# A gated token-mixing block, then a Mamba-2 state-space block, final RMS norm

A Trainium2 kernel in Tile, and a series of changes to it. Each change is traced through the code, then its result is given.

The kernel takes 1024 tokens of width 1024 through two residual blocks, and `split` divides each large matmul operand into an F32R high and low part so that `mm3` can form the product from three matmuls. `Block` replaces the eight products of a 2x2 block multiplication by seven, with the token combinations "S1" to "S4" held in `HS` or `H2` and the weight combinations built in `prep`. Intermediates such as `v_d`, `y_d`, `z_d` and `g_d` go through DRAM tiles, and the state-space part interleaves `proj_steps` of one group with `ssd_steps` of the group before. All SBUF tiles outside `cst` come from tags with a fixed number of slots, among them sixteen `s8`, six `q4` and three `k2`, and the PSUM accumulators use three `acc2` slots and two `sm` slots. Dependencies tracked on each tile order the engines and the DMAs, and a tile's slot returns after its last access.

## The inputs

The reference program's inputs, by name, type and shape:

~~~text
x: float32 [1, 1024, 1024]
norm_w: float32 [2, 1024]
final_norm_w: float32 [1024]
a_w_in: float32 [1, 1024, 6144]
a_ln_w: float32 [1, 2048]
a_ln_b: float32 [1, 2048]
a_w_s: float32 [1, 8, 128, 128]
a_b_s: float32 [1, 8, 128]
a_w_out: float32 [1, 2048, 1024]
b_w_in: float32 [1, 1024, 6176]
b_conv_w: float32 [1, 4, 4096]
b_conv_b: float32 [1, 4096]
b_dt_bias: float32 [1, 32]
b_a_log: float32 [1, 32]
b_d_skip: float32 [1, 32]
b_norm_w: float32 [1, 2048]
b_w_out: float32 [1, 2048, 1024]
~~~

## The kernel

This version passes the check below.

~~~python
from contextlib import ExitStack
import concourse.bass as bass
import concourse.tile as tile
from concourse import mybir
from concourse.masks import make_identity
from concourse._compat import with_exitstack
F32 = mybir.dt.float32
F32R = mybir.dt.float32r
AF = mybir.ActivationFunctionType
ALU = mybir.AluOpType
PSUM = bass.MemoryType.PSUM
DRAM = bass.MemoryType.DRAM
P = 128
T = 1024
D = 1024
DI = 2048
NT = T // P
KD = D // P
KI = DI // P
G = 8
NH = 32
NORM_EPS = 1e-6
LN_EPS = 1e-5
ACC2 = 3
@with_exitstack
def kernel_body(
    ctx: ExitStack,
    tc: tile.TileContext,
    x: bass.AP,
    norm_w: bass.AP,
    final_norm_w: bass.AP,
    a_w_in: bass.AP,
    a_ln_w: bass.AP,
    a_ln_b: bass.AP,
    a_w_s: bass.AP,
    a_b_s: bass.AP,
    a_w_out: bass.AP,
    b_w_in: bass.AP,
    b_conv_w: bass.AP,
    b_conv_b: bass.AP,
    b_dt_bias: bass.AP,
    b_a_log: bass.AP,
    b_d_skip: bass.AP,
    b_norm_w: bass.AP,
    b_w_out: bass.AP,
    out: bass.AP,
):
    nc = tc.nc
    x = x[0]
    out = out[0]
    a_w_in, a_w_out = a_w_in[0], a_w_out[0]
    b_w_in, b_w_out = b_w_in[0], b_w_out[0]
    cst = ctx.enter_context(tc.tile_pool(name="cst", bufs=1))
    sb = ctx.enter_context(tc.tile_pool(name="sb", bufs=1))
    ps = ctx.enter_context(tc.tile_pool(name="ps", bufs=1, space=PSUM))
    dr = ctx.enter_context(tc.tile_pool(name="dr", bufs=1, space=DRAM))
    def s8(shape, name, dt=F32):
        return sb.tile(shape, dt, name=name, tag="s8", bufs=16)
    def q4(shape, name):
        return sb.tile(shape, F32, name=name, tag="q4", bufs=6)
    def k2(shape, name, dt=F32):
        return sb.tile(shape, dt, name=name, tag="k2", bufs=3)
    def k1(shape, name):
        return sb.tile(shape, F32, name=name, tag="k1", bufs=3)
    def tiny(shape, name):
        return sb.tile(shape, F32, name=name, tag="tiny", bufs=8)
    def wr(shape, name="wr"):
        return sb.tile(shape, F32, name=name, tag="wr", bufs=4)
    def wh(shape):
        return sb.tile(shape, F32R, name="wh", tag="wh", bufs=3)
    def wl(shape):
        return sb.tile(shape, F32R, name="wl", tag="wl", bufs=3)
    def acc2(name):
        return ps.tile([P, 2, 512], F32, name=name, tag="acc2", bufs=ACC2)
    def sm(name):
        return ps.tile([P, 512], F32, name=name, tag="sm", bufs=8 - 2 * ACC2)
    def split(hi, lo, src):
        nc.scalar.copy(out=hi, in_=src)
        nc.vector.tensor_tensor(out=lo, in0=src, in1=hi.bitcast(F32), op=ALU.subtract)
    def load_w(srcs, kt, name):
        n = sum(s.shape[1] for s in srcs)
        raw = wr([P, kt, n])
        o = 0
        for s in srcs:
            w = s.shape[1]
            nc.sync.dma_start(out=raw[:, :, o:o + w], in_=s.rearrange("(k p) n -> p k n", p=P))
            o += w
        hi, lo = wh([P, kt, n]), wl([P, kt, n])
        split(hi, lo, raw)
        return hi, lo
    def mm3(o, l, r, start, stop):
        nc.tensor.matmul(out=o, lhsT=l[0], rhs=r[0], start=start, stop=False)
        nc.tensor.matmul(out=o, lhsT=l[0], rhs=r[1], start=False, stop=False)
        nc.tensor.matmul(out=o, lhsT=l[1], rhs=r[0], start=False, stop=stop)
    def rsqrt(dst, src, scale, eps, n, rows=P):
        v = tiny([P, 8], "rv")[:rows, :n]
        r = tiny([P, 8], "rr")[:rows, :n]
        u = tiny([P, 8], "ru")[:rows, :n]
        nc.vector.tensor_scalar(v, src, scale, eps, ALU.mult, ALU.add)
        nc.gpsimd.tensor_tensor(r, v, mhalf[:rows, :n], ALU.pow)
        nc.vector.tensor_tensor(u, r, r, ALU.mult)
        nc.vector.tensor_tensor(u, u, v, ALU.mult)
        nc.vector.tensor_scalar(u, u, -0.5, 1.5, ALU.mult, ALU.add)
        nc.vector.tensor_tensor(dst, r, u, ALU.mult)
    ident = cst.tile([P, P], F32, name="ident")
    make_identity(nc, ident)
    ones = cst.tile([P, P], F32, name="ones")
    nc.vector.memset(ones, 1.0)
    mask = cst.tile([P, P], F32, name="mask")
    nc.gpsimd.affine_select(out=mask, in_=ones, pattern=[[1, P]], compare_op=ALU.is_ge,
                            fill=0.0, base=0, channel_multiplier=-1)
    mhalf = cst.tile([P, 8], F32, name="mhalf")
    nc.vector.memset(mhalf, -0.5)
    def put_tokens(H, t, row, f, f0, s3):
        th, tt = t // 4, t % 4
        sl = slice(tt * P, (tt + 1) * P)
        def put(name, src):
            hi, lo = H[name]
            split(hi[:, :, sl], lo[:, :, sl], src)
        for kh in range(2):
            tp = sm("tp")
            for k in range(4):
                nc.tensor.transpose(out=tp[:, k * P:(k + 1) * P],
                                    in_=row[:, (kh * 4 + k) * P:(kh * 4 + k + 1) * P], identity=ident)
            nc.scalar.copy(out=f[:, kh], in_=tp.rearrange("p (k t) -> p k t", k=4))
        if th == 0:
            put("A11", f[:, 0])
            put("A12", f[:, 1])
        else:
            put("A22", f[:, 1])
            PT = nc.gpsimd.tensor_tensor
            PT(out=f[:, 1], in0=f[:, 0], in1=f[:, 1], op=ALU.add)
            PT(out=s3, in0=f0[:, 0], in1=f[:, 0], op=ALU.subtract)
            nc.vector.tensor_tensor(out=f0[:, 0], in0=f[:, 1], in1=f0[:, 0], op=ALU.subtract)
            put("S2", f0[:, 0])
            PT(out=f0[:, 1], in0=f0[:, 1], in1=f0[:, 0], op=ALU.subtract)
            put("S3", s3)
            put("S1", f[:, 1])
            put("S4", f0[:, 1])
    def new_H(names):
        return {n: (s8([P, 4, 512], "hh", F32R), s8([P, 4, 512], "hl", F32R)) for n in names}
    nwb = [k2([P, 512], "nwb") for _ in range(2)]
    xr = x.rearrange("(c p) d -> c p d", p=P)
    HS = new_H(("A11", "A12", "A22", "S1", "S2", "S3", "S4"))
    class Block:
        def __init__(self, H, W, token_major, done, eng=nc.vector):
            self.H, self.W, self.token_major, self.done, self.eng = H, W, token_major, done, eng
            self.b, self.Y, self.acc = {}, {}, {}
        def load(self, kh, j):
            r = wr([P, 4, 256])
            nc.sync.dma_start(out=r, in_=self.W(kh, j).rearrange("(k p) n -> p k n", p=P))
            self.b[kh, j] = r
        def prep(self, n):
            b, TT = self.b, self.eng.tensor_tensor
            if n == 1:
                src = b[0, 0]
            elif n == 2:
                src = b[1, 0]
            elif n == 4:
                self.t1 = q4([P, 4, 256], "t1")
                self.t2 = q4([P, 4, 256], "t2")
                TT(out=self.t1, in0=b[0, 1], in1=b[0, 0], op=ALU.subtract)
                TT(out=self.t2, in0=b[1, 1], in1=self.t1, op=ALU.subtract)
                TT(out=b[1, 0], in0=self.t2, in1=b[1, 0], op=ALU.subtract)
                src = b[1, 0]
            elif n == 6:
                src = self.t2
            elif n == 7:
                TT(out=b[0, 1], in0=b[1, 1], in1=b[0, 1], op=ALU.subtract)
                src = b[0, 1]
            elif n == 5:
                src = self.t1
            else:
                src = b[1, 1]
            h_, l_ = wh([P, 4, 256]), wl([P, 4, 256])
            split(h_, l_, src)
            self.Y[n] = (h_, l_)
        def mm(self, n, i):
            Xh, Xl = self.H[("A11", "A12", "S4", "A22", "S1", "S2", "S3")[n - 1]]
            Y = self.Y[n]
            if n not in self.acc:
                self.acc[n] = acc2("acc")
            acc = self.acc[n][:, i]
            if self.token_major:
                for j in range(2):
                    s = slice((2 * i + j) * P, (2 * i + j + 1) * P)
                    for k in range(4):
                        mm3(acc[:, j * 256:(j + 1) * 256], [Xh[:, k, s], Xl[:, k, s]], [y_[:, k, :] for y_ in Y],
                            k == 0, k == 3)
            else:
                m = slice(i * P, (i + 1) * P)
                for k in range(4):
                    mm3(acc, [y_[:, k, m] for y_ in Y], [Xh[:, k, :], Xl[:, k, :]], k == 0, k == 3)
            self.post(n, i, acc)
        def post(self, n, i, a):
            TT = nc.vector.tensor_tensor
            if n == 1:
                if i == 0:
                    self.u2 = q4([P, 2, 512], "u2")
                nc.scalar.copy(out=self.u2[:, i], in_=a)
            elif n == 2:
                self.done("C11", i, a, self.u2[:, i])
            elif n == 6:
                TT(out=self.u2[:, i], in0=a, in1=self.u2[:, i], op=ALU.add)
            elif n == 7:
                if i == 0:
                    self.u3 = q4([P, 2, 512], "u3")
                TT(out=self.u3[:, i], in0=a, in1=self.u2[:, i], op=ALU.add)
                self.done("C21", i, self.acc[4][:, i], self.u3[:, i])
            elif n == 5:
                TT(out=self.u2[:, i], in0=a, in1=self.u2[:, i], op=ALU.add)
                self.done("C22", i, a, self.u3[:, i])
            elif n == 3:
                self.done("C12", i, a, self.u2[:, i])
        def run(self):
            for kh, j in ((0, 0), (1, 0), (0, 1), (1, 1)):
                self.load(kh, j)
            for n in (1, 2, 4, 6, 7, 5, 3):
                self.prep(n)
                for i in range(2):
                    self.mm(n, i)
    v_d = [dr.tile([P, NT, 256], F32, name=f"v_d{g}") for g in range(G)]
    stats = cst.tile([P, NT, G, 6], F32, name="stats")
    def v_block(gp, eng=nc.vector):
        def done(name, i, a, b):
            th, j = int(name[1]) - 1, int(name[2]) - 1
            g = 2 * gp + j
            vt = k2([P, 2, 256], "vt")
            vf = vt.rearrange("p a b -> p (a b)")
            if name == "C21":
                nc.vector.tensor_tensor(out=vf, in0=b, in1=a, op=ALU.subtract)
            else:
                nc.vector.tensor_tensor(out=vf, in0=a, in1=b, op=ALU.add)
            t0 = th * 4 + 2 * i
            for q in range(2):
                nc.vector.bn_stats(out=stats[:, t0 + q, g, :], in_=vt[:, q, :])
            nc.sync.dma_start(out=v_d[g][:, t0:t0 + 2, :], in_=vt)
        def W(kh, j):
            c = 2 * DI + (2 * gp + j) * 256
            return a_w_in[kh * 512:(kh + 1) * 512, c:c + 256]
        return Block(HS, W, True, done, eng)
    blk0 = v_block(0, nc.gpsimd)
    F = {}
    def tokens(ts_, rows):
        ss = tiny([P, 8], "ss")
        n = len(ts_)
        for i in range(n):
            junk = acc2("junk").rearrange("p a b -> p (a b)")
            nc.scalar.activation(junk, rows[i], AF.Square, accum_out=ss[:, i:i + 1])
        rs = tiny([P, 8], "rs")
        rsqrt(rs[:, 0:n], ss[:, 0:n], 1.0 / D, NORM_EPS, n)
        for i, t in enumerate(ts_):
            for kh in range(2):
                xh = rows[i][:, kh * 512:(kh + 1) * 512]
                nc.vector.scalar_tensor_tensor(xh, xh, rs[:, i:i + 1], nwb[kh], ALU.mult, ALU.mult)
            F[t] = rows[i].rearrange("p (h k t) -> p h k t", h=2, k=4)
            put_tokens(HS, t, rows[i], F[t], F.get(t - 4), F[t][:, 0])
    xps = []
    for pr in range(2):
        xp = s8([P, 2, D], "xp")
        xps.append(xp)
        for j in range(2):
            nc.sync.dma_start(out=xp[:, j, :], in_=xr[2 * pr + j])
        if pr == 0:
            for h in range(2):
                nc.sync.dma_start(out=nwb[h], in_=norm_w[0, h * 512:(h + 1) * 512].partition_broadcast(P))
        blk0.load(pr, 0)
    blk0.load(0, 1)
    blk0.load(1, 1)
    for pr in range(2):
        tokens([2 * pr, 2 * pr + 1], [xps[pr][:, 0, :], xps[pr][:, 1, :]])
        blk0.prep(pr + 1)
    for i in range(2):
        blk0.mm(1, i)
        blk0.mm(2, i)
    blk0.prep(4)
    for t in range(4, 8):
        xrow = q4([P, D], "xrow")
        nc.sync.dma_start(out=xrow, in_=xr[t])
        tokens([t], [xrow])
    for n in (4, 6, 7, 5, 3):
        if n != 4:
            blk0.prep(n)
        for i in range(2):
            blk0.mm(n, i)
    prow = k2([P, P], "prow")
    nc.sync.dma_start(out=prow, in_=b_conv_w[0].rearrange("k (c p) -> (k c) p", p=P))
    prow2 = k2([P, P], "prow2")
    for o, ap in ((0, a_ln_w), (16, a_ln_b), (32, b_norm_w), (48, b_conv_b)):
        n = ap.shape[1] // P
        nc.sync.dma_start(out=prow2[o:o + n, :], in_=ap[0].rearrange("(c p) -> c p", p=P))
    tp = sm("tp")
    nc.tensor.transpose(out=tp[:, 0:P], in_=prow, identity=ident)
    nc.tensor.transpose(out=tp[:, P:P + 80], in_=prow2[:80, :], identity=ident[:80, :80])
    par = cst.tile([P, 208], F32, name="par")
    nc.scalar.copy(out=par, in_=tp[:, 0:208])
    convw = lambda k, c: par[:, k * 32 + c:k * 32 + c + 1]
    lnw = lambda c: par[:, 128 + c:129 + c]
    lnb = lambda c: par[:, 144 + c:145 + c]
    bnw = lambda c: par[:, 160 + c:161 + c]
    convb = lambda c: par[:, 176 + c:177 + c]
    for gp in range(G // 2):
        if gp:
            v_block(gp).run()
        if gp == 1:
            ws = q4([P, G, P], "ws")
            nc.sync.dma_start(out=ws, in_=a_w_s[0].rearrange("g t s -> t g s"))
            nc.gpsimd.affine_select(out=ws, in_=ws, pattern=[[0, G], [-1, P]], compare_op=ALU.is_ge,
                                    fill=0.0, base=0, channel_multiplier=1)
            bsb = q4([P, G, P], "bsb")
            nc.sync.dma_start(out=bsb, in_=a_b_s[0].rearrange("g t -> (g t)").partition_broadcast(P))
            wcT_d = dr.tile([P, G, P], F32, name="wcT_d")
            addb_d = dr.tile([P, G, 2, P], F32, name="addb_d")
            for h in range(2):
                tp = sm("tp")
                for k in range(4):
                    nc.tensor.transpose(out=tp[:, k * P:(k + 1) * P], in_=ws[:, h * 4 + k, :], identity=ident)
                wc = k2([P, 4, P], "wc")
                nc.scalar.copy(out=wc, in_=tp.rearrange("p (k t) -> p k t", k=4))
                nc.sync.dma_start(out=wcT_d[:, 4 * h:4 * h + 4, :], in_=wc)
                tp = sm("tp")
                nc.tensor.matmul(out=tp, lhsT=ones, rhs=wc, start=True, stop=True)
                ab = q4([P, 4, 2, P], "ab")
                for k in range(4):
                    g = h * 4 + k
                    for m in range(2):
                        nc.vector.scalar_tensor_tensor(ab[:, k, m, :], tp[:, k * P:(k + 1) * P], lnb(2 * g + m),
                                                       bsb[:, g, :], ALU.mult, ALU.add)
                nc.sync.dma_start(out=addb_d[:, 4 * h:4 * h + 4], in_=ab)
    mv = cst.tile([P, NT, 2], F32, name="mv")
    for t in range(NT):
        nc.vector.bn_aggr(out=mv[:, t, :], in_=stats[:, t])
    vr = cst.tile([P, NT], F32, name="vr")
    rsqrt(vr, mv[:, :, 1], 1.0, LN_EPS, NT)
    y_d = []
    for g in range(G):
        v = s8([P, NT, 256], "v")
        nc.sync.dma_start(out=v, in_=v_d[g])
        mw = sb.tile([P, 3, P], F32, name="mw", tag="mw", bufs=1)
        nc.sync.dma_start(out=mw[:, 0, :], in_=wcT_d[:, g, :])
        nc.sync.dma_start(out=mw[:, 1:3, :], in_=addb_d[:, g])
        for t in range(NT):
            nc.vector.tensor_scalar(v[:, t, :], v[:, t, :], mv[:, t, 0:1], vr[:, t:t + 1],
                                    ALU.subtract, ALU.mult)
        y = s8([P, 2, T], "y")
        def done_zu(name, i, a, b):
            th, j = int(name[1]) - 1, int(name[2]) - 1
            ym = y[:, i, th * 512:(th + 1) * 512]
            TT = nc.vector.tensor_tensor
            if j == 0:
                if name == "C11":
                    TT(out=ym, in0=a, in1=b, op=ALU.add)
                else:
                    TT(out=ym, in0=b, in1=a, op=ALU.subtract)
                nc.scalar.activation(ym, ym, AF.Silu)
            else:
                TT(out=b, in0=a, in1=b, op=ALU.add)
                TT(out=ym, in0=b, in1=ym, op=ALU.mult)
        Block(HS, lambda kh, j: a_w_in[kh * 512:(kh + 1) * 512, j * DI + g * 256:j * DI + (g + 1) * 256],
              False, done_zu).run()
        for m in range(2):
            c = g * 2 + m
            for th in range(2):
                mx = sm("mx")
                for q in range(4):
                    nc.tensor.matmul(out=mx[:, q * P:(q + 1) * P], lhsT=v[:, th * 4 + q, m * P:(m + 1) * P],
                                     rhs=mw[:, 0, :], start=True, stop=True)
                tmp = k2([P, 4, P], "mxs")
                nc.vector.scalar_tensor_tensor(
                    tmp, mx.rearrange("p (a b) -> p a b", a=4), lnw(c),
                    mw[:, 1 + m, :].unsqueeze(1).broadcast_to([P, 4, P]), ALU.mult, ALU.add)
                yv = y[:, m, th * 512:(th + 1) * 512].rearrange("p (a b) -> p a b", a=4)
                nc.vector.tensor_tensor(out=yv, in0=tmp, in1=yv, op=ALU.mult)
        yd = dr.tile([P, 2, T], F32, name=f"y_d{g}")
        y_d.append(yd)
        nc.sync.dma_start(out=yd, in_=y)
    class Out:
        def __init__(self, src, w, scale, res, stage):
            self.src, self.w, self.scale, self.res, self.stage = src, w, scale, res, stage
            self.R, self.rows, self.ss, self.acc = {}, {}, {}, {}
        def prep(self, th, g):
            j = g % 2
            if j == 0:
                self.raw = s8([P, 4, 512], "yraw")
                self.R[th, g // 2] = (s8([P, 4, 512], "yh", F32R), s8([P, 4, 512], "yl", F32R))
            raw = self.raw[:, 2 * j:2 * j + 2, :]
            nc.sync.dma_start(out=raw, in_=self.src[g][:, :, th * 512:(th + 1) * 512])
            if self.scale is not None:
                self.scale(raw, g, th)
            hi, lo = self.R[th, g // 2]
            split(hi[:, 2 * j:2 * j + 2, :], lo[:, 2 * j:2 * j + 2, :], raw)
        def step(self, th, nb, g):
            if g == 0:
                self.acc[th, nb] = [acc2("ao") for _ in range(2)]
            acc = self.acc[th, nb]
            W = load_w([self.w[g * 256:(g + 1) * 256, nb * 512:(nb + 1) * 512]], 2, "wo")
            for tt in range(4):
                for k in range(2):
                    kk = 2 * (g % 2) + k
                    l = [m[:, kk, tt * P:(tt + 1) * P] for m in self.R[th, g // 2]]
                    mm3(acc[tt // 2][:, tt % 2, :], l, [m[:, k, :] for m in W], g == 0 and k == 0,
                        g == G - 1 and k == 1)
        def evac(self, th, nb):
            acc = self.acc.pop((th, nb))
            for tt in range(4):
                if nb == 0:
                    self.rows[th, tt] = q4([P, D], "row")
                    self.ss[th, tt] = tiny([P, 8], "ss")
                cl = slice(nb * 512, (nb + 1) * 512)
                r = self.rows[th, tt][:, cl]
                xs = k2([P, 512], "res")
                nc.sync.dma_start(out=xs, in_=self.res(th * 4 + tt)[:, cl])
                nc.vector.tensor_tensor(out=r, in0=acc[tt // 2][:, tt % 2, :], in1=xs, op=ALU.add)
                junk = sb.tile([P, 512], mybir.dt.bfloat16, name="junk", tag="k1", bufs=3)
                nc.scalar.activation(junk, r, AF.Square, accum_out=self.ss[th, tt][:, nb:nb + 1])
                if self.stage is not None:
                    st = k2([P, 512], "stage")
                    nc.scalar.copy(out=st, in_=r)
                    nc.sync.dma_start(out=self.stage[th * 4 + tt][:, cl], in_=st)
        def rstd(self, th, tt):
            ss = self.ss.pop((th, tt))
            nc.vector.tensor_tensor(out=ss[:, 2:3], in0=ss[:, 0:1], in1=ss[:, 1:2], op=ALU.add)
            rsqrt(ss[:, 3:4], ss[:, 2:3], 1.0 / D, NORM_EPS, 1)
            return ss[:, 3:4]
    h1_d = [dr.tile([P, D], F32, name=f"h1_d{t}") for t in range(NT)]
    nwb = q4([P, D], "nwb")
    nc.sync.dma_start(out=nwb, in_=norm_w[1, :].partition_broadcast(P))
    ao = Out(y_d, a_w_out, None, lambda t: xr[t], h1_d)
    H2 = {}
    def finish_a(th, tt):
        row = ao.rows.pop((th, tt))
        nc.vector.scalar_tensor_tensor(row, row, ao.rstd(th, tt), nwb, ALU.mult, ALU.mult)
        if tt == 0:
            H2.update(new_H(("A11", "A12") if th == 0 else ("A22", "S1", "S2", "S3", "S4")))
        if th == 0:
            if tt % 2 == 0:
                F2[tt // 2] = s8([P, 2, 2, 4, P], "f2")
            put_tokens(H2, tt, row, F2[tt // 2][:, tt % 2], None, None)
        else:
            f = row.rearrange("p (h k t) -> p h k t", h=2, k=4)
            put_tokens(H2, 4 + tt, row, f, F2[tt // 2][:, tt % 2], k2([P, 4, P], "s3"))
            nc.sync.dma_start(out=f21_d[:, :, tt * P:(tt + 1) * P], in_=f[:, 0])
    F2 = {}
    f21_d = dr.tile([P, 4, 512], F32, name="f21_d")
    for g in range(G):
        ao.prep(0, g)
        ao.step(0, 0, g)
    ao.evac(0, 0)
    for g in range(G):
        ao.step(0, 1, g)
        if g % 2:
            ao.prep(1, g - 1)
            ao.prep(1, g)
    ao.evac(0, 1)
    for g in range(G):
        ao.step(1, 0, g)
        if g % 2 == 0:
            finish_a(0, g // 2)
    ao.evac(1, 0)
    for g in range(G):
        ao.step(1, 1, g)
    ao.evac(1, 1)
    hv = cst.tile([P, 4], F32, name="hv")
    nc.sync.dma_start(out=hv[0:32, 0:1], in_=b_dt_bias[0].rearrange("(h o) -> h o", o=1))
    for q in range(4):
        nc.sync.dma_start(out=hv[q * 32:(q + 1) * 32, 1:2], in_=b_a_log[0].rearrange("(h o) -> h o", o=1))
    dsk = cst.tile([P, 16], F32, name="dsk")
    dskv = b_d_skip[0].rearrange("(c f) -> f c", f=2)
    for f in range(2):
        nc.sync.dma_start(out=dsk[f * 64:(f + 1) * 64, :], in_=dskv[f].partition_broadcast(64))
    nA = hv[:, 2:3]
    nc.scalar.activation(nA, hv[:, 1:2], AF.Exp)
    nc.vector.tensor_scalar(nA, nA, -1.0, None, ALU.mult)
    c0 = DI + DI + 2048
    raw = wr([P, 8, 32])
    nc.sync.dma_start(out=raw, in_=b_w_in[:, c0:c0 + 32].rearrange("(k p) n -> p k n", p=P))
    wdh, wdl = wh([P, 8, 32]), wl([P, 8, 32])
    split(wdh, wdl, raw)
    dtr = cst.tile([P, 256], F32, name="dtr")
    z_d = [dr.tile([P, 2, T], F32, name=f"z_d{g}") for g in range(G)]
    def z_block(b, eng=nc.vector):
        def done(name, i, a, u):
            th, j = int(name[1]) - 1, int(name[2]) - 1
            zt = k2([P, 512], "zt")
            if name == "C21":
                nc.vector.tensor_tensor(out=zt, in0=u, in1=a, op=ALU.subtract)
            else:
                nc.vector.tensor_tensor(out=zt, in0=a, in1=u, op=ALU.add)
            nc.scalar.activation(zt, zt, AF.Silu)
            nc.sync.dma_start(out=z_d[2 * b + j][:, i, th * 512:(th + 1) * 512], in_=zt)
        return Block(H2, lambda kh, j: b_w_in[kh * 512:(kh + 1) * 512, (2 * b + j) * 256:(2 * b + j + 1) * 256],
                     False, done, eng)
    def dt_mm(th):
        pd = sm("pd")
        for k in range(8):
            mm3(pd[0:32, :], [m[:, k, :] for m in (wdh, wdl)],
                [m[:, k % 4, :] for m in H2[f"A{th + 1}{k // 4 + 1}"]], k == 0, k == 7)
        for j in range(2):
            q = th * 2 + j
            nc.scalar.activation(dtr[q * 32:(q + 1) * 32, :], pd[0:32, j * 256:(j + 1) * 256], AF.Identity,
                                 bias=hv[0:32, 0:1])
    zb = [z_block(b) for b in range(4)]
    dt_mm(0)
    for kh, j in ((0, 0), (1, 0), (0, 1), (1, 1)):
        zb[0].load(kh, j)
    for n in (1, 2):
        zb[0].prep(n)
        for i in range(2):
            zb[0].mm(n, i)
        for i in range(2):
            finish_a(1, 2 * (n - 1) + i)
    for n in (4, 6, 7, 5, 3):
        zb[0].prep(n)
        for i in range(2):
            zb[0].mm(n, i)
    for b in range(1, 4):
        zb[b].run()
    raw = s8([P, 4, 512], "f21")
    nc.sync.dma_start(out=raw, in_=f21_d)
    H2.update(new_H(("A21",)))
    split(*H2["A21"], raw)
    dt_mm(1)
    dtw = s8([P, 6, 256], "dtw")
    e_, s_, s2, p_ = (dtw[:, i, :] for i in range(4))
    V = nc.vector
    V.scalar_tensor_tensor(e_, dtr, -1.0, dtr, ALU.mult, ALU.min)
    nc.scalar.activation(e_, e_, AF.Exp)
    V.tensor_scalar(s_, e_, 2.0, None, ALU.add)
    V.reciprocal(s_, s_)
    V.tensor_tensor(s_, s_, e_, ALU.mult)
    V.tensor_tensor(s2, s_, s_, ALU.mult)
    V.tensor_scalar(p_, s2, 1.0 / 17, None, ALU.mult)
    for k in range(7, 0, -1):
        V.scalar_tensor_tensor(p_, p_, 1.0 / (2 * k + 1), s2, ALU.add, ALU.mult)
    V.scalar_tensor_tensor(p_, p_, 1.0, s_, ALU.add, ALU.mult)
    V.tensor_scalar(s2, dtr, 0.0, None, ALU.max)
    dt = dtr
    V.scalar_tensor_tensor(dt, p_, 2.0, s2, ALU.mult, ALU.add)
    cs = dtw[:, 4, :]
    dA = dtw[:, 0, :]
    V.tensor_scalar(dA, dt, nA, None, ALU.mult)
    for j in range(2):
        V.tensor_tensor_scan(cs[:, j * P:(j + 1) * P], ones, dA[:, j * P:(j + 1) * P], 0.0, ALU.mult, ALU.add)
    ecs = dtw[:, 1, :]
    nc.scalar.activation(ecs, cs, AF.Exp)
    dte = dtw[:, 2, :]
    for j in range(2):
        V.tensor_scalar(dte[:, j * P:(j + 1) * P], cs[:, j * P:(j + 1) * P], cs[:, j * P + P - 1:j * P + P], -1.0,
                        ALU.subtract, ALU.mult)
    nc.scalar.activation(dte, dte, AF.Exp)
    cs_d = dr.tile([8, NH, P], F32, name="cs_d")
    ecs_d = dr.tile([8, NH, P], F32, name="ecs_d")
    dec_d = dr.tile([8, NH], F32, name="dec_d")
    for q in range(4):
        rs_ = slice(q * 32, (q + 1) * 32)
        for sc, src in ((cs_d, cs), (ecs_d, ecs)):
            nc.sync.dma_start(out=sc[2 * q:2 * q + 2].rearrange("c h l -> h c l"),
                              in_=src[rs_, :].rearrange("h (c l) -> h c l", c=2))
        for j in range(2):
            nc.sync.dma_start(out=dec_d[2 * q + j].rearrange("(h o) -> h o", o=1),
                              in_=ecs[rs_, j * P + P - 1:j * P + P])
    tk = s8([P, 2048], "tk")
    tok = tk[:, 0:768].rearrange("p (v c r) -> p v c r", v=3, c=2)
    decb = tk[:, 768:1024]
    for i, src in enumerate((dt, dte, cs)):
        tp = sm("tp")
        for j in range(2):
            nc.tensor.transpose(out=tp[:, j * P:(j + 1) * P], in_=src[:, j * P:(j + 1) * P], identity=ident)
        nc.scalar.copy(out=tok[:, i], in_=tp[:, 0:256].rearrange("p (c r) -> p c r", c=2))
    nc.sync.dma_start(out=decb, in_=dec_d.rearrange("c h -> (c h)").partition_broadcast(P))
    def tokc(v, c, g):
        q, j = c // 2, c % 2
        return tok[:, v, j, q * 32 + 4 * g:q * 32 + 4 * g + 4]
    def proj_steps(g, st):
        X = s8([P, 2, T], "X")
        BC = s8([P, 2, T], "BC")
        st.update(X=X, BC=BC)
        for kind, cols in (("x", (DI + g * 256, DI + g * 256 + 128)),
                           ("bc", (2 * DI + g * P, 2 * DI + 1024 + g * P))):
            def srcs(kh):
                r = slice(kh * 512, (kh + 1) * 512)
                if kind == "bc":
                    return [b_w_in[r, c:c + P] for c in cols]
                return [b_w_in[r, cols[0]:cols[0] + 256]]
            W = [load_w(srcs(kh), 4, "wb") for kh in range(2)]
            acc = [acc2("ab") for _ in range(2)]
            for kh in range(2):
                for m in range(2):
                    for th in range(2):
                        for k in range(4):
                            l = [w[:, k, m * P:(m + 1) * P] for w in W[kh]]
                            r = [h_[:, k, :] for h_ in H2[f"A{th + 1}{kh + 1}"]]
                            mm3(acc[m][:, th, :], l, r, kh == 0 and k == 0, kh == 1 and k == 3)
                        yield
            for m in range(2):
                a = acc[m].rearrange("p a b -> p (a b)")
                dst = (X if kind == "x" else BC)[:, m, :]
                ch = (cols[m] - DI) // P
                nc.scalar.activation(dst, a, AF.Identity, scale=convw(3, ch), bias=convb(ch))
                for s in range(1, 4):
                    V.scalar_tensor_tensor(dst[:, s:], a[:, :T - s], convw(3 - s, ch), dst[:, s:],
                                           ALU.mult, ALU.add)
        for t_ in (X, BC):
            nc.scalar.activation(t_, t_, AF.Silu)
    gd = []
    ss_d = dr.tile([G, T], F32, name="ss_d")
    rs_d = dr.tile([G, T], F32, name="rs_d")
    def ssd_steps(g, st):
        X, BC = st["X"], st["BC"]
        Z = s8([P, 2, T], "Z")
        nc.sync.dma_start(out=Z, in_=z_d[g])
        E = s8([P, 2, 8, P], "E")
        for f in range(2):
            for pt in range(2):
                nc.sync.dma_start(out=E[f * 64:(f + 1) * 64, pt],
                                  in_=ecs_d[:, 4 * g + 2 * pt + f, :].partition_broadcast(64))
        work = {}
        state = [None]
        def stage_a(c):
            cl = slice(c * P, (c + 1) * P)
            w = q4([P, 1024], "cw")
            xdt = w[:, 0:256].rearrange("p (h d) -> p h d", h=4)
            xdw = w[:, 256:512].rearrange("p (h d) -> p h d", h=4)
            btok, cbm = w[:, 512:640], w[:, 640:768]
            if c % 2 == 0:
                csb = q4([P, 2, 4, P], "csb")
                nc.sync.dma_start(
                    out=csb.rearrange("p c h l -> p c (h l)"),
                    in_=cs_d[c:c + 2, 4 * g:4 * g + 4, :].rearrange("c h l -> c (h l)").partition_broadcast(P))
                work["csb"] = csb
            csb = work["csb"]
            tp = sm("tp")
            for i, src in enumerate((X[:, 0, cl], X[:, 1, cl], BC[:, 0, cl])):
                nc.tensor.transpose(out=tp[:, i * P:(i + 1) * P], in_=src, identity=ident)
            nc.tensor.matmul(out=tp[:, 384:512], lhsT=BC[:, 0, cl], rhs=BC[:, 1, cl], start=True, stop=True)
            V.tensor_tensor(out=xdt, in0=tp[:, 0:256].rearrange("p (h d) -> p h d", h=4),
                            in1=tokc(0, c, g).unsqueeze(2).broadcast_to([P, 4, 64]), op=ALU.mult)
            if c < 7:
                nc.gpsimd.tensor_tensor(out=xdw, in0=xdt,
                                        in1=tokc(1, c, g).unsqueeze(2).broadcast_to([P, 4, 64]), op=ALU.mult)
                nc.scalar.copy(out=btok, in_=tp[:, 256:384])
            V.tensor_tensor(out=cbm, in0=tp[:, 384:512], in1=mask, op=ALU.mult)
            wl = k2([P, 4, P], "wls")
            for j in range(4):
                nc.scalar.activation(wl[:, j, :], csb[:, c % 2, j, :], AF.Relu, scale=-1.0,
                                     bias=tokc(2, c, g)[:, j:j + 1])
            nc.scalar.activation(wl, wl, AF.Exp, scale=-1.0)
            V.tensor_tensor(out=wl, in0=wl, in1=cbm.unsqueeze(1).broadcast_to([P, 4, P]), op=ALU.mult)
            work[c] = (w, xdt, xdw, btok, wl)
        def stage_b(c):
            cl = slice(c * P, (c + 1) * P)
            w, xdt, xdw, btok, wl = work.pop(c)
            yy = sm("yy")
            for j in range(4):
                pt, f = j // 2, j % 2
                nc.tensor.matmul(out=yy[f * 64:(f + 1) * 64, pt * P:(pt + 1) * P], lhsT=xdt[:, j, :],
                                 rhs=wl[:, j, :], start=True, stop=True)
            if c > 0:
                for pt in range(2):
                    nc.tensor.matmul(out=yy[:, 256 + pt * P:384 + pt * P],
                                     lhsT=state[0][:, pt * P:(pt + 1) * P], rhs=BC[:, 1, cl],
                                     start=True, stop=True)
            if c < 7:
                sp = sm("sp")
                nc.tensor.matmul(out=sp[:, 0:256], lhsT=btok, rhs=xdw, start=True, stop=True)
                s_new = k1([P, 256], "state")
                if c == 0:
                    V.tensor_copy(out=s_new, in_=sp[:, 0:256])
                else:
                    db = decb[:, c * NH + 4 * g:c * NH + 4 * g + 4].unsqueeze(2).broadcast_to([P, 4, 64])
                    V.tensor_tensor(out=s_new.rearrange("p (h d) -> p h d", h=4),
                                    in0=state[0].rearrange("p (h d) -> p h d", h=4), in1=db, op=ALU.mult)
                    V.tensor_tensor(out=s_new, in0=sp[:, 0:256], in1=s_new, op=ALU.add)
                state[0] = s_new
            t2 = w[:, 768:1024].rearrange("p (m l) -> p m l", m=2)
            for pt in range(2):
                V.scalar_tensor_tensor(t2[:, pt, :], X[:, pt, cl], dsk[:, 2 * g + pt:2 * g + pt + 1],
                                       yy[:, pt * P:(pt + 1) * P], ALU.mult, ALU.add)
            if c > 0:
                t1 = k1([P, 2, P], "t1")
                V.tensor_tensor(out=t1, in0=yy[:, 256:512].rearrange("p (m l) -> p m l", m=2),
                                in1=E[:, :, c, :], op=ALU.mult)
                V.tensor_tensor(out=t2, in0=t2, in1=t1, op=ALU.add)
            V.tensor_tensor(out=Z[:, :, cl], in0=Z[:, :, cl], in1=t2, op=ALU.mult)
        stage_a(0)
        yield
        for c in range(8):
            if c < 7:
                stage_a(c + 1)
                yield
            stage_b(c)
            yield
        g_d = dr.tile([P, 2, T], F32, name=f"g_d{g}")
        gd.append(g_d)
        nc.sync.dma_start(out=g_d, in_=Z)
        sq = [q4([P, T], "gsq") for _ in range(2)]
        for m in range(2):
            nc.scalar.activation(sq[m], Z[:, m, :], AF.Square)
        V.tensor_tensor(out=sq[0], in0=sq[0], in1=sq[1], op=ALU.add)
        sr = q4([1, T], "srow")
        for th in range(2):
            pr = sm("pr")
            nc.tensor.matmul(out=pr[0:1, :], lhsT=ones[:, 0:1], rhs=sq[0][:, th * 512:(th + 1) * 512],
                             start=True, stop=True)
            nc.scalar.copy(out=sr[:, th * 512:(th + 1) * 512], in_=pr[0:1, :])
        nc.sync.dma_start(out=ss_d[g:g + 1, :], in_=sr)
        sv = tiny([P, 8], "sv")
        nc.sync.dma_start(out=sv, in_=ss_d[g].rearrange("(p c) -> p c", c=8))
        rv = tiny([P, 8], "rvv")
        rsqrt(rv, sv, 1.0 / 256, NORM_EPS, 8)
        nc.sync.dma_start(out=rs_d[g].rearrange("(p c) -> p c", c=8), in_=rv)
        yield
    def interleave(a, na, b, nb):
        ia = 0
        for i in range(nb):
            next(b, None)
            while ia * nb < (i + 1) * na:
                next(a, None)
                ia += 1
        for _ in b:
            pass
        for _ in a:
            pass
    prev = None
    for g in range(G):
        st = {}
        pj = proj_steps(g, st)
        if prev is None:
            for _ in pj:
                pass
        else:
            interleave(ssd_steps(g - 1, prev), 18, pj, 16)
        prev = st
    def gscale(raw, g, th):
        rb = k2([P, 512], "rb")
        nc.sync.dma_start(out=rb, in_=rs_d[g, th * 512:(th + 1) * 512].partition_broadcast(P))
        for m in range(2):
            V.scalar_tensor_tensor(raw[:, m, :], raw[:, m, :], bnw(2 * g + m), rb, ALU.mult, ALU.mult)
    outr = out.rearrange("(c p) d -> c p d", p=P)
    bo = Out(gd, b_w_out, gscale, lambda t: h1_d[t], None)
    def finish_b(th, tt):
        row = bo.rows.pop((th, tt))
        nc.vector.scalar_tensor_tensor(row, row, bo.rstd(th, tt), fnwb, ALU.mult, ALU.mult)
        nc.sync.dma_start(out=outr[th * 4 + tt], in_=row)
    def bo_first():
        for g in range(G - 1):
            bo.prep(0, g)
            bo.step(0, 0, g)
            yield
    interleave(ssd_steps(G - 1, prev), 18, bo_first(), 7)
    fnwb = q4([P, D], "fnwb")
    nc.sync.dma_start(out=fnwb, in_=final_norm_w.partition_broadcast(P))
    bo.prep(0, G - 1)
    bo.step(0, 0, G - 1)
    bo.evac(0, 0)
    for g in range(G):
        bo.step(0, 1, g)
        if g % 2:
            bo.prep(1, g - 1)
            bo.prep(1, g)
    bo.evac(0, 1)
    for g in range(G):
        bo.step(1, 0, g)
        if g % 2 == 0:
            finish_b(0, g // 2)
    bo.evac(1, 0)
    for g in range(G):
        bo.step(1, 1, g)
    bo.evac(1, 1)
    for tt in range(4):
        finish_b(1, tt)
_INS = ['x', 'norm_w', 'final_norm_w', 'a_w_in', 'a_ln_w', 'a_ln_b', 'a_w_s', 'a_b_s', 'a_w_out', 'b_w_in',
        'b_conv_w', 'b_conv_b', 'b_dt_bias', 'b_a_log', 'b_d_skip', 'b_norm_w', 'b_w_out']
_OUTS = [((1, 1024, 1024), 'float32')]
def kernel(**inputs):
    import numpy as _np
    import concourse.bacc as _bacc
    import concourse.tile as _tile
    from concourse import mybir as _mybir
    from concourse.bass_utils import run_bass_kernel_spmd as _run
    nc = _bacc.Bacc("TRN2", target_bir_lowering=False, num_devices=1)
    arrays, args = {}, []
    for name in _INS:
        a = _np.ascontiguousarray(inputs[name])
        arrays[f"in_{name}_dram"] = a
        args.append(nc.dram_tensor(f"in_{name}_dram", a.shape, _mybir.dt.from_np(a.dtype), kind="ExternalInput").ap())
    for i, (shape, dtype) in enumerate(_OUTS):
        dt = _mybir.dt.from_np(_np.dtype(dtype))
        args.append(nc.dram_tensor(f"out_{i}_dram", shape, dt, kind="ExternalOutput").ap())
    with _tile.TileContext(nc) as tc:
        kernel_body(tc, *args)
    r = _run(nc, [arrays], core_ids=[0])
    got = tuple(r.results[0][f"out_{i}_dram"] for i in range(len(_OUTS)))
    return got[0]
~~~

## The check

Each version is built for the chip and then run in the instruction-level simulator with its race detector on. The run must end, and the outputs must be finite and agree with the reference within bounds. A version can fail by a data race (a PSUM bank conflict among them), a semaphore race, a deadlock, NaN or inf, wrong values, a read of memory that it has not written, or a refusal by the build. The simulator fills memory that was never written with NaN and refuses most reads of bytes that still belong to an earlier tile. Tile gives a tile its slot at its first write; tiles of one tag take their slots in the order in which the code first writes them, while other ready work may be reordered; a deadlock over slots is found when the kernel is built.

## Change 1, to the kernel above

~~~diff
--- before.py
+++ after.py
@@ -111,32 +111,33 @@
                             fill=0.0, base=0, channel_multiplier=-1)
     mhalf = cst.tile([P, 8], F32, name="mhalf")
     nc.vector.memset(mhalf, -0.5)
-    def put_tokens(H, t, row, f, f0, s3):
+    def put_tokens(H, t, row, f0, full):
         th, tt = t // 4, t % 4
         sl = slice(tt * P, (tt + 1) * P)
         def put(name, src):
             hi, lo = H[name]
             split(hi[:, :, sl], lo[:, :, sl], src)
+        f = row.rearrange("p (h k t) -> p h k t", h=2, k=4)
         for kh in range(2):
             tp = sm("tp")
             for k in range(4):
                 nc.tensor.transpose(out=tp[:, k * P:(k + 1) * P],
                                     in_=row[:, (kh * 4 + k) * P:(kh * 4 + k + 1) * P], identity=ident)
             nc.scalar.copy(out=f[:, kh], in_=tp.rearrange("p (k t) -> p k t", k=4))
-        if th == 0:
-            put("A11", f[:, 0])
-            put("A12", f[:, 1])
-        else:
-            put("A22", f[:, 1])
+        for kh in range(2):
+            if th == 0 or kh == 1 or full:
+                put(f"A{th + 1}{kh + 1}", f[:, kh])
+        if th == 1:
+            a11, a12 = f0(0), f0(1)
             PT = nc.gpsimd.tensor_tensor
             PT(out=f[:, 1], in0=f[:, 0], in1=f[:, 1], op=ALU.add)
-            PT(out=s3, in0=f0[:, 0], in1=f[:, 0], op=ALU.subtract)
-            nc.vector.tensor_tensor(out=f0[:, 0], in0=f[:, 1], in1=f0[:, 0], op=ALU.subtract)
-            put("S2", f0[:, 0])
-            PT(out=f0[:, 1], in0=f0[:, 1], in1=f0[:, 0], op=ALU.subtract)
-            put("S3", s3)
+            PT(out=f[:, 0], in0=a11, in1=f[:, 0], op=ALU.subtract)
+            nc.vector.tensor_tensor(out=a11, in0=f[:, 1], in1=a11, op=ALU.subtract)
+            put("S2", a11)
+            PT(out=a12, in0=a12, in1=a11, op=ALU.subtract)
+            put("S3", f[:, 0])
             put("S1", f[:, 1])
-            put("S4", f0[:, 1])
+            put("S4", a12)
     def new_H(names):
         return {n: (s8([P, 4, 512], "hh", F32R), s8([P, 4, 512], "hl", F32R)) for n in names}
     nwb = [k2([P, 512], "nwb") for _ in range(2)]
@@ -254,7 +255,7 @@
                 xh = rows[i][:, kh * 512:(kh + 1) * 512]
                 nc.vector.scalar_tensor_tensor(xh, xh, rs[:, i:i + 1], nwb[kh], ALU.mult, ALU.mult)
             F[t] = rows[i].rearrange("p (h k t) -> p h k t", h=2, k=4)
-            put_tokens(HS, t, rows[i], F[t], F.get(t - 4), F[t][:, 0])
+            put_tokens(HS, t, rows[i], lambda kh: F[t - 4][:, kh], False)
     xps = []
     for pr in range(2):
         xp = s8([P, 2, D], "xp")
@@ -431,17 +432,13 @@
         row = ao.rows.pop((th, tt))
         nc.vector.scalar_tensor_tensor(row, row, ao.rstd(th, tt), nwb, ALU.mult, ALU.mult)
         if tt == 0:
-            H2.update(new_H(("A11", "A12") if th == 0 else ("A22", "S1", "S2", "S3", "S4")))
-        if th == 0:
-            if tt % 2 == 0:
-                F2[tt // 2] = s8([P, 2, 2, 4, P], "f2")
-            put_tokens(H2, tt, row, F2[tt // 2][:, tt % 2], None, None)
-        else:
-            f = row.rearrange("p (h k t) -> p h k t", h=2, k=4)
-            put_tokens(H2, 4 + tt, row, f, F2[tt // 2][:, tt % 2], k2([P, 4, P], "s3"))
-            nc.sync.dma_start(out=f21_d[:, :, tt * P:(tt + 1) * P], in_=f[:, 0])
-    F2 = {}
-    f21_d = dr.tile([P, 4, 512], F32, name="f21_d")
+            H2.update(new_H(("A11", "A12") if th == 0 else ("A21", "A22", "S1", "S2", "S3", "S4")))
+        def f0(kh):
+            r = k2([P, 4, P], "f0")
+            hi, lo = (m[:, :, tt * P:(tt + 1) * P].bitcast(F32) for m in H2[f"A1{kh + 1}"])
+            nc.gpsimd.tensor_tensor(out=r, in0=hi, in1=lo, op=ALU.add)
+            return r
+        put_tokens(H2, th * 4 + tt, row, f0, True)
     for g in range(G):
         ao.prep(0, g)
         ao.step(0, 0, g)
@@ -487,7 +484,7 @@
             else:
                 nc.vector.tensor_tensor(out=zt, in0=a, in1=u, op=ALU.add)
             nc.scalar.activation(zt, zt, AF.Silu)
-            nc.sync.dma_start(out=z_d[2 * b + j][:, i, th * 512:(th + 1) * 512], in_=zt)
+            nc.gpsimd.dma_start(out=z_d[2 * b + j][:, i, th * 512:(th + 1) * 512], in_=zt)
         return Block(H2, lambda kh, j: b_w_in[kh * 512:(kh + 1) * 512, (2 * b + j) * 256:(2 * b + j + 1) * 256],
                      False, done, eng)
     def dt_mm(th):
@@ -513,13 +510,9 @@
         zb[0].prep(n)
         for i in range(2):
             zb[0].mm(n, i)
+    dt_mm(1)
     for b in range(1, 4):
         zb[b].run()
-    raw = s8([P, 4, 512], "f21")
-    nc.sync.dma_start(out=raw, in_=f21_d)
-    H2.update(new_H(("A21",)))
-    split(*H2["A21"], raw)
-    dt_mm(1)
     dtw = s8([P, 6, 256], "dtw")
     e_, s_, s2, p_ = (dtw[:, i, :] for i in range(4))
     V = nc.vector
~~~

The change transposes tokens in place in `row`, rebuilds first-half values from `H2`'s hi and lo parts, keeps "A21" in `H2` instead of `f21_d`, and moves `dt_mm(1)` and the `z_d` stores. Two things are to be checked: whether the sixteen `s8` slots suffice for all `H2` pairs and the tiles live beside them, and whether `put_tokens` reads each operand before its in-place overwrite.

`H2` now has eight names with a high and a low tile each, sixteen `s8` tiles. "A11" and "A12" take four in `finish_a(0, 0)`, beside the eight `yh` and `yl` tiles of `R[1, 0]` to `R[1, 3]`. The other twelve are first written in `finish_a(1, 0)`, whose `row` is finished by `ao.evac(1, 1)` after the last matmul on `R`. The z blocks take no `s8` tile of their own, and `proj_steps` reads only "A" names, so `zb[3]` is the last reader of "S1" to "S4". Eight slots then return, enough for `dtw`, `tk`, two `X` and `BC` pairs, `Z` and `E`.

In `put_tokens` the transposes read a half of `row` before the copy overwrites it, and `put` takes "A21" and "A22" before any arithmetic. The sum into `f[:, 1]` reads both halves, then `a11 - f[:, 0]` still sees the original half. Only then is `a11` replaced, and `a12` subtracts that new value, as "S4" needs. In the second block `a11` and `a12` are fresh `k2` tiles holding high plus low, so `H2` stays intact.

Verdict: it passes the check.

Result: the version passed the check.

## Change 2, on top of change 1

~~~diff
--- before.py
+++ after.py
@@ -484,7 +484,7 @@
             else:
                 nc.vector.tensor_tensor(out=zt, in0=a, in1=u, op=ALU.add)
             nc.scalar.activation(zt, zt, AF.Silu)
-            nc.gpsimd.dma_start(out=z_d[2 * b + j][:, i, th * 512:(th + 1) * 512], in_=zt)
+            nc.sync.dma_start(out=z_d[2 * b + j][:, i, th * 512:(th + 1) * 512], in_=zt)
         return Block(H2, lambda kh, j: b_w_in[kh * 512:(kh + 1) * 512, (2 * b + j) * 256:(2 * b + j + 1) * 256],
                      False, done, eng)
     def dt_mm(th):
@@ -497,6 +497,7 @@
             nc.scalar.activation(dtr[q * 32:(q + 1) * 32, :], pd[0:32, j * 256:(j + 1) * 256], AF.Identity,
                                  bias=hv[0:32, 0:1])
     zb = [z_block(b) for b in range(4)]
+    zb[0].eng = nc.gpsimd
     dt_mm(0)
     for kh, j in ((0, 0), (1, 0), (0, 1), (1, 1)):
         zb[0].load(kh, j)
@@ -564,6 +565,8 @@
     def tokc(v, c, g):
         q, j = c // 2, c % 2
         return tok[:, v, j, q * 32 + 4 * g:q * 32 + 4 * g + 4]
+    for b in range(1, 4):
+        zb[b].run()
     def proj_steps(g, st):
         X = s8([P, 2, T], "X")
         BC = s8([P, 2, T], "BC")
~~~

The change returns the `z_d` stores to `nc.sync`, sets `zb[0].eng` to `nc.gpsimd`, and adds a loop running `zb[1]` to `zb[3]` after `tokc`, keeping the existing loop. Two things are to be checked: whether every `self.acc[n]` that `mm` uses in either loop can hold one of the three `acc2` slots, and whether `dtw` and `tk` get `s8` slots while `H2` is needed.

`mm` creates an accumulator only under `if n not in self.acc`, and `self.acc` survives `run`. The second loop calls the same `zb[1]` objects, so its `mm(1, i)` writes the `self.acc[1]` of the first loop. A slot returns after the tile's last access, which now lies in the second loop. In the first run of `zb[1]`, `acc[1]`, `acc[2]` and `acc[4]` take all three `acc2` slots, and `acc[6]` waits.

The second `mm(1, i)` needs a new `wh` tile, first written after those that the first loop still owes. The three `wh` slots hold `Y[6]`, `Y[7]` and `Y[5]`, and `Y[3]` waits for one. Their readers `mm(6, i)`, `mm(7, i)` and `mm(5, i)` wait for `acc[6]` and its successors. So `acc[6]` waits for the second loop, which waits for `wh`, which waits for `acc[6]`.

`H2` fills all sixteen `s8` slots, and "S1" to "S4" are released only after the z blocks have read them. With `zb[1]` stopped at `n` = 6 none returns, so `dtw` and, behind it, `tk` get no slot.

Verdict: it deadlocks.

Result: the version deadlocked.

~~~text
DeadlockException: Deadlock detected!
Tile dtw_7136 (needed by I-7137, InstTensorScalarPtr from kernel.py::520) is waiting for a slot of tag 's8' of pool 'sb' (bufs=16); all of that tag's slots are held by hh_5211, hh_5213, hh_5940, hh_5942, hh_5944, hh_5946, hh_5948, hh_5950, hl_5212, hl_5214, hl_5941, hl_5943, hl_5945, hl_5947, hl_5949, hl_5951.
Tile wr_6624 (needed by I-6625, InstDMACopy from kernel.py::152) is waiting for a slot of tag 'wr' (without tag= or offset=, a tile's tag is its name) of pool 'sb' (bufs=4); all of that tag's slots are held by wr_6365, wr_6618, wr_6620, wr_6622.
Tile acc_6474 (needed by I-6475, InstMatmult from kernel.py::92) is waiting for a slot of tag 'acc2' of pool 'ps' (bufs=3); all of that tag's slots are held by acc_6371, acc_6403, acc_6445.
[cut]
~~~

## Change 3, on top of change 1

~~~diff
--- before.py
+++ after.py
@@ -484,7 +484,7 @@
             else:
                 nc.vector.tensor_tensor(out=zt, in0=a, in1=u, op=ALU.add)
             nc.scalar.activation(zt, zt, AF.Silu)
-            nc.gpsimd.dma_start(out=z_d[2 * b + j][:, i, th * 512:(th + 1) * 512], in_=zt)
+            nc.sync.dma_start(out=z_d[2 * b + j][:, i, th * 512:(th + 1) * 512], in_=zt)
         return Block(H2, lambda kh, j: b_w_in[kh * 512:(kh + 1) * 512, (2 * b + j) * 256:(2 * b + j + 1) * 256],
                      False, done, eng)
     def dt_mm(th):
@@ -497,6 +497,7 @@
             nc.scalar.activation(dtr[q * 32:(q + 1) * 32, :], pd[0:32, j * 256:(j + 1) * 256], AF.Identity,
                                  bias=hv[0:32, 0:1])
     zb = [z_block(b) for b in range(4)]
+    zb[0].eng = nc.gpsimd
     dt_mm(0)
     for kh, j in ((0, 0), (1, 0), (0, 1), (1, 1)):
         zb[0].load(kh, j)
@@ -529,8 +530,8 @@
     V.tensor_scalar(s2, dtr, 0.0, None, ALU.max)
     dt = dtr
     V.scalar_tensor_tensor(dt, p_, 2.0, s2, ALU.mult, ALU.add)
-    cs = dtw[:, 4, :]
-    dA = dtw[:, 0, :]
+    cs = dtw[:, 5, :]
+    dA = dtw[:, 1, :]
     V.tensor_scalar(dA, dt, nA, None, ALU.mult)
     for j in range(2):
         V.tensor_tensor_scan(cs[:, j * P:(j + 1) * P], ones, dA[:, j * P:(j + 1) * P], 0.0, ALU.mult, ALU.add)
~~~

The change moves `cs` to row 5 and `dA` to row 1 of `dtw`, returns the `z_d` stores to `nc.sync`, and sets `zb[0].eng` to `nc.gpsimd`. Two things are to be checked: whether `dA` is fully read by the scans before `ecs` is written to the same row, and whether `cs` lies inside `dtw` on a row nothing else overwrites while it is needed.

Row 1 of `dtw` first holds `s_`, last read by `V.scalar_tensor_tensor(p_, p_, 1.0, s_, ALU.add, ALU.mult)`. `V.tensor_scalar(dA, dt, nA, None, ALU.mult)` comes after that and overwrites a dead value. Two scans read the halves of `dA` and write the halves of `cs`. `nc.scalar.activation(ecs, cs, AF.Exp)` then writes row 1, and it reads all 256 columns of `cs`, so it needs both scans to have finished. The write into a row that the scans read is tracked as well, so `dA` is consumed first.

`dtw` is `s8([P, 6, 256], "dtw")`, with rows 0 to 5, so row 5 is the last row inside it. `e_`, `s_`, `s2` and `p_` use rows 0 to 3, `ecs` uses row 1 and `dte` row 2, and no line writes row 5 but the scans. Its readers are `ecs`, `dte`, the stores into `cs_d` and the transposes into `tok`, and they all find `cs` there. The GpSimd subtractions in `prep` of `zb[0]` use only `wr` and `q4` tiles in SBUF, and the loads of `Z` wait on the tracked `z_d` stores.

Verdict: it passes the check.

Result: the version passed the check.

## Change 4, on top of change 1

~~~diff
--- before.py
+++ after.py
@@ -409,15 +409,13 @@
                     self.ss[th, tt] = tiny([P, 8], "ss")
                 cl = slice(nb * 512, (nb + 1) * 512)
                 r = self.rows[th, tt][:, cl]
-                xs = k2([P, 512], "res")
-                nc.sync.dma_start(out=xs, in_=self.res(th * 4 + tt)[:, cl])
-                nc.vector.tensor_tensor(out=r, in0=acc[tt // 2][:, tt % 2, :], in1=xs, op=ALU.add)
+                nc.vector.tensor_tensor(out=r, in0=acc[tt // 2][:, tt % 2, :], in1=r, op=ALU.add)
                 junk = sb.tile([P, 512], mybir.dt.bfloat16, name="junk", tag="k1", bufs=3)
                 nc.scalar.activation(junk, r, AF.Square, accum_out=self.ss[th, tt][:, nb:nb + 1])
                 if self.stage is not None:
                     st = k2([P, 512], "stage")
                     nc.scalar.copy(out=st, in_=r)
-                    nc.sync.dma_start(out=self.stage[th * 4 + tt][:, cl], in_=st)
+                    nc.gpsimd.dma_start(out=self.stage[th * 4 + tt][:, cl], in_=st)
         def rstd(self, th, tt):
             ss = self.ss.pop((th, tt))
             nc.vector.tensor_tensor(out=ss[:, 2:3], in0=ss[:, 0:1], in1=ss[:, 1:2], op=ALU.add)
@@ -484,7 +482,7 @@
             else:
                 nc.vector.tensor_tensor(out=zt, in0=a, in1=u, op=ALU.add)
             nc.scalar.activation(zt, zt, AF.Silu)
-            nc.gpsimd.dma_start(out=z_d[2 * b + j][:, i, th * 512:(th + 1) * 512], in_=zt)
+            nc.sync.dma_start(out=z_d[2 * b + j][:, i, th * 512:(th + 1) * 512], in_=zt)
         return Block(H2, lambda kh, j: b_w_in[kh * 512:(kh + 1) * 512, (2 * b + j) * 256:(2 * b + j + 1) * 256],
                      False, done, eng)
     def dt_mm(th):
@@ -497,6 +495,7 @@
             nc.scalar.activation(dtr[q * 32:(q + 1) * 32, :], pd[0:32, j * 256:(j + 1) * 256], AF.Identity,
                                  bias=hv[0:32, 0:1])
     zb = [z_block(b) for b in range(4)]
+    zb[0].eng = nc.gpsimd
     dt_mm(0)
     for kh, j in ((0, 0), (1, 0), (0, 1), (1, 1)):
         zb[0].load(kh, j)
~~~

The change removes the `xs` tile and its load from `evac`, adds `r` to the accumulator instead, issues the `stage` stores from `nc.gpsimd`, and alters two engine choices for the z blocks. Two things are to be checked: whether `r` holds the residual `self.res(th * 4 + tt)[:, cl]` when the addition reads it, and whether each `st` keeps its `k2` slot until its store has read it.

With `nb == 0`, `evac` makes `self.rows[th, tt] = q4([P, D], "row")`, and `r` is a 512-column slice of it. The next instruction is the addition with `in1=r` and `out=r`. No DMA or engine writes those columns earlier, because the removed load went into `xs` and nothing now calls `self.res`. The tile gets its slot at its first write, and that write is this same addition, so its input can only be what the slot held before. The `q4` slots have served `u2`, `u3`, `t1` and `t2` of the earlier blocks.

Each `st` is written by `nc.scalar.copy` and read by one store. Its `k2` slot returns after that read, whether `nc.sync` or `nc.gpsimd` issues the store, so this place holds.

The first `row` is read in `ao.evac(0, 0)` at `tt` = 0, where the addition takes bytes of an earlier tile. The missing residual is the other side of the same fault: neither `xr[t]` nor `h1_d[t]` is added anywhere, so a chip too would compute wrong sums, and the unwritten read comes before any output is compared.

Verdict: it reads memory that it has not written, or goes out of bounds.

Result: the version read memory that it had not written, or went out of bounds.

~~~text
RuntimeError: Attempt to read data for sbuf tensor row_4818 (id: 466) accessed memory that's potentially conflicting with
  - u2_3987 (line 60, id: 380)
~~~
